# A change to a kernel

A Trainium2 kernel in raw Bass. Each change is traced through the code before it is run; then its result is given, and at the end why.

## The inputs

From the reference program:

~~~python
D_MODEL = 1024
BATCH = 1
SEQ = 1024
DEPTH = 2
N_META = 16
HEAD_DIM = 64
N_HEADS = D_MODEL // HEAD_DIM
N_A_LAYERS = DEPTH // 2
N_B_LAYERS = DEPTH - N_A_LAYERS
DECAY_LORA = 64
ICLR_LORA = 64
VRES_LORA = 32
Q_BLOCK = 128
NORM_EPS = 1e-6
GN_EPS = 64e-5
A_IN_WIDTH = 4 * D_MODEL + DECAY_LORA + ICLR_LORA
kernel_name = "yoco_rwkv7_fox_hybrid"
_drawn_inputs = setup_inputs
def setup_inputs(seed: int = 0) -> dict:
    key = jax.random.key(seed)
    ks = iter(jax.random.split(key, 40))
    D, H, NA, NB = D_MODEL, N_HEADS, N_A_LAYERS, N_B_LAYERS
    def nrm(shape, scale):
        return scale * jax.random.normal(next(ks), shape, jnp.float32)
    def unif(shape):
        return jax.random.uniform(next(ks), shape, jnp.float32, 0.05, 0.95)
    return {
        "x": nrm((BATCH, SEQ, D), 1.0),
        "meta_tokens": nrm((N_META, D), 1.0),
        "a_norm": 1.0 + nrm((NA, D), 0.1),
        "a_w_in": nrm((NA, D, A_IN_WIDTH), D ** -0.5),
        "a_shift_mu": unif((NA, A_IN_WIDTH)),
        "a_vres_down": nrm((NA - 1, D, VRES_LORA), D ** -0.5),
        "a_vres_mu": unif((NA - 1, VRES_LORA)),
        "a_vres_up": nrm((NA - 1, VRES_LORA, D), VRES_LORA ** -0.5),
        "a_vres_bias": 0.5 + nrm((NA - 1, D), 0.1),
        "a_decay_up": nrm((NA, DECAY_LORA, D), 0.5 * DECAY_LORA ** -0.5),
        "a_decay_bias": -0.5 + nrm((NA, D), 0.5),
        "a_iclr_up": nrm((NA, ICLR_LORA, D), ICLR_LORA ** -0.5),
        "a_iclr_bias": nrm((NA, D), 0.1),
        "a_k_k": 0.85 + nrm((NA, D), 0.05),
        "a_k_a": 1.0 + nrm((NA, D), 0.05),
        "a_r_k": nrm((NA, D), 0.1),
        "a_gn_w": 1.0 + nrm((NA, D), 0.1),
        "a_gn_b": nrm((NA, D), 0.02),
        "a_w_out": nrm((NA, D, D), 0.5 * D ** -0.5),
        "kv_norm": 1.0 + nrm((D,), 0.1),
        "kv_w": nrm((D, 2 * D + H), D ** -0.5),
        "kv_f_bias": 3.0 + nrm((H,), 0.5),
        "k_norm": 1.0 + nrm((HEAD_DIM,), 0.1),
        "b_norm": 1.0 + nrm((NB, D), 0.1),
        "b_w_in": nrm((NB, D, 2 * D), D ** -0.5),
        "b_q_norm": 1.0 + nrm((NB, HEAD_DIM), 0.1),
        "b_w_out": nrm((NB, D, D), 0.5 * D ** -0.5),
    }
def setup_inputs(seed=0):
    import zlib
    import numpy as np
    out = dict(_drawn_inputs(seed))
    spreads = {}
    factors = {'meta_tokens': 3.75,
     'a_decay_up': 3.6,
     'a_iclr_bias': 5.31,
     'a_k_k': 8.0,
     'a_k_a': 4.152,
     'a_gn_b': 8.0,
     'kv_norm': 4.775,
     'kv_f_bias': 2.835,
     'k_norm': 8.0,
     'b_norm': 4.862,
     'b_q_norm': 7.581}
    for name, (base, spread) in spreads.items():
        noise = np.random.default_rng([zlib.crc32(name.encode()), seed]).standard_normal(out[name].shape)
        drawn = base * np.exp(spread * noise) if base else spread * noise
        out[name] = __import__('jax').numpy.asarray(drawn.astype(out[name].dtype))
    for name, factor in factors.items():
        out[name] = (out[name] * factor).astype(out[name].dtype)
    return out
~~~

## The kernel

This version passes the check below. Parts that the changes do not touch are left out, as marked.

~~~python
from contextlib import ExitStack
import numpy as np
import concourse.bass as bass
from concourse import mybir
F32 = mybir.dt.float32
F32R = mybir.dt.float32r
BF16 = mybir.dt.bfloat16
ALU = mybir.AluOpType
ACT = mybir.ActivationFunctionType
AX = mybir.AxisListType
P = 128
D = 1024
SEQ = 1024
META = 16
T = SEQ + META
HD = 64
H = D // HD
KO = D // P
SEG = 348
TP = 3 * SEG
CH = 64
NT = 9
# ... lines 23 to 32 left out
SCALE = HD ** -0.5
(Q_MUR, Q_MUK, Q_MUV, Q_MUZ, Q_DB, Q_IB, Q_KK, Q_KA, Q_RK, Q_GW, Q_GB,
 Q_NR, Q_NK, Q_NV, Q_NZ, Q_HDB, Q_HIB, Q_NKA) = range(18)
NQ = 18
ROW_LORA, ROW_AN, ROW_KVN, ROW_BN, ROW_KN, ROW_QN, NROWS = 88, 89, 97, 105, 113, 114, 115
C_LORA = NQ * KO
C_AN, C_KVN, C_BN, C_KN, C_QN, C_NLORA = (C_LORA + 1, C_LORA + 9, C_LORA + 17, C_LORA + 25,
                                          C_LORA + 26, C_LORA + 27)
NCOLS = C_LORA + 28
class Signals:
# ... lines 43 to 48 stand in the diff
        self.up_loaded = sem("up_loaded")
        self.w_loaded0 = sem("w_loaded0")
        self.w_loaded1 = sem("w_loaded1")
# ... lines 52 to 55 left out
        self.proj_done = sem("proj_done")
# ... lines 57 to 63 stand in the diff
        self.x_evac = sem("x_evac")
        self.xt_stored = sem("xt_stored")
        self.h_sq = sem("h_sq")
        self.h_sumsq = sem("h_sumsq")
        self.h_ln = sem("h_ln")
        self.h_rstd = sem("h_rstd")
        self.xn_mul = sem("xn_mul")
        self.x_hi = sem("x_hi")
        self.x_lo = sem("x_lo")
# ... lines 73 to 131 left out
        self.s_done = sem("s_done")
# ... lines 133 to 139 stand in the diff
        self.gn_rstd = sem("gn_rstd")
# ... lines 141 to 198 left out
def build(nc, x, meta, rows, w_in, up, w_out, kv_w, f_bias, b_w_in, b_w_out, ident_d, masks_d, levels_d,
          causal_d, out):
    ctx = ExitStack()
    with ctx:
# ... lines 203 to 209 stand in the diff
        X_DONE, X_COPIED = (S.x_done0, S.x_done1), (S.x_copied0, S.x_copied1)
        H_LOADED, C_ROWS = (S.h_loaded0, S.h_loaded1), (S.c_rows0, S.c_rows1)
        xt_scr = nc.dram_tensor("xt_scr", (P, KO * TP), F32, kind="Internal").ap()
        oa_scr = nc.dram_tensor("oa_scr", (KO, P, TP), F32, kind="Internal").ap()
        ob_scr = nc.dram_tensor("ob_scr", (KO, P, SEQ), F32, kind="Internal").ap()
        c_scr = nc.dram_tensor("c_scr", (H, 2, TP), F32, kind="Internal").ap()
        ident = sb("ident", [P, P])
# ... lines 217 to 220 left out
        all_ones = sb("all_ones", [P, P])
# ... lines 222 to 225 left out
        params = sb("params", [P, NCOLS])
# ... lines 227 to 229 left out
        EPS_RMS, EPS_GN, LN_BACK = (cst[:, i:i + 1] for i in range(3))
        xh = sb("xh", [P, KO, TP], F32R)
        xl = sb("xl", [P, KO, TP], F32R)
        wr = sb("wr", [P, 2, KO, P])
        wh = sb("wh", [P, 4, KO, P], F32R)
        wl = sb("wl", [P, 4, KO, P], F32R)
# ... lines 236 to 248 left out
        ps = ctx.enter_context(nc.psum_tensor("ps", [P, 8, 512], F32))
        at = [0]
        def carve(n):
            at[0] += n
            assert at[0] <= ARENA, at[0]
            return arena[:, at[0] - n:at[0]]
# ... lines 255 to 257 left out
            return arena_b[:, at[0] - n:at[0]]
# ... lines 259 to 265 stand in the diff
        SEG_T = [(0, META + 2 * P)] + [(META + i * P, META + (i + 2) * P) for i in (2, 4, 6)]
        NSEG, SW = len(SEG_T), META + 2 * P
        reset = [carve(SW), carve(2 * P)]
        ar = carve(2 * NT * P).rearrange("p (a t) -> p a t", a=2)
        b_t, k_t, v_t = carve(3 * P), carve(3 * P), carve(3 * P)
# ... lines 271 to 287 left out
        at[0] = tiles_at
        mut_lo = carve(TP + 1)
        at[0] = front_at
        osq = [carve(TP), carve(TP)]
        at[0] = 0
# ... lines 293 to 298 left out
        at[0] = 6 * TP
# ... lines 300 to 302 left out
        at[0] = 0
# ... lines 304 to 307 left out
        G = [ps[:, 0:3, 0:SEG], ps[:, 3:6, 0:SEG]]
# ... lines 309 to 311 left out
        def param(c, n=1):
            return params[:, c:c + n]
        def q(i):
            return pp[:, i:i + 1]
        def f32(a):
# ... lines 317 to 322 stand in the diff
        N_B = N_F + 1
# ... lines 324 to 333 left out
        KSEG = [(t, i, 512 * i, min(512 * i + 512, META + (t + 1) * P)) for t in range(KO)
# ... lines 335 to 481 left out
        def _(sp_):
            sync = sp_
            for dst, src in ((ident[:, :], ident_d), (masks[:, :], masks_d), (levels[:, :], levels_d),
                             (causal_f, causal_d), (fb_in[0:H, :], f_bias)):
# ... lines 486 to 495 stand in the diff
                    if not isinstance(wait, int):
                        sync.sem_inc(S.w_asked, 1)
                sync.dma_start(wr[:, slot, :, 0:src.shape[2]], src).then_inc(W_LOADED[slot], 16)
# ... lines 499 to 510 left out
            sync.wait_ge(S.b_tilde, NSEG * KO)
# ... lines 512 to 518 stand in the diff
                    load_w(n, wo[:, :, (k - 1) * P:k * P], n % 2, n)
            for m in range(KO):
                if m >= 2:
                    sync.wait_ge(XT_LOADED[m % 2], 16 * (m // 2))
                sync.dma_start(h_t[:, m, :], xt_scr[:, m * TP:(m + 1) * TP]).then_inc(XT_LOADED[m % 2], 16)
# ... lines 524 to 533 left out
            sync.wait_ge(S.stacked, 10 * KO)
# ... lines 535 to 541 stand in the diff
                if m >= 2:
                    sync.wait_ge(S.fin_sum, m - 1)
                sync.dma_start(hres[m % 2], xt_scr[:, m * TP + META:m * TP + T]).then_inc(H_LOADED[m % 2], 16)
# ... lines 545 to 557 left out
        def _(pool):
            pool.memset(f32(ones_r[:, :]), 1.0).then_inc(S.setup_pool, 1)
            pool.memset(head_ones[:, :], 0.0).then_inc(S.setup_pool, 1)
            pool.wait_ge(S.setup_pool, 2)
            for e in range(2):
# ... lines 563 to 571 stand in the diff
                                   param(gain, KO).unsqueeze(2).to_broadcast([P, KO, width]),
                                   ALU.mult).then_inc(S.w_scaled, 1)
            def round_pool(p, s_, steps):
                F, n3 = NSEG * p + s_ + 1, NSEG * p + s_ - 3
                s1 = (s_ + 1) % NSEG
                t0, t1 = SEG_T[s1]
                n = t1 - t0
                dst = slice(3 * P - n, 3 * P)
                for st_ in steps:
# ... lines 581 to 583 left out
                    if kind == "decay":
                        pool.wait_ge(S.cumlog, F + 1)
                        pool.tensor_tensor(lw[:, 0:n], cum[:, 0:n], lw[:, 0:n], ALU.subtract).then_inc(S.cum_before, 1)
                    elif kind == "kraw":
# ... lines 588 to 590 left out
                        pool.tensor_tensor(kr[:, 0:n], kr[:, 0:n], mix[:, 0:n], ALU.mult).then_inc(S.k_new, 1)
# ... lines 592 to 596 left out
                    elif kind == "anorm":
                        pool.wait_ge(S.kk_norm, F + 1)
                        pool.wait_ge(S.kk_sumsq, F + 1)
                        pool.tensor_tensor(sq[:, 0:n], kk[:, 0:n], aa[:, 0:n], ALU.mult).then_inc(S.kk_a, 1)
                        pool.wait_ge(S.kk_a, F + 1)
                        pool.tensor_tensor(b_t[:, dst], sq[:, 0:n], cum[:, 0:n], ALU.mult).then_inc(S.b_tilde, 1)
                    elif kind == "split":
                        j, half = st_[1:]
# ... lines 605 to 613 left out
                    elif kind == "gn3":
# ... lines 615 to 618 left out
                            pool.sem_inc(S.out_free, 1)
# ... lines 620 to 626 stand in the diff
            round_pool(0, 0, round_order(0, True, False, False, True, False, False))
# ... lines 628 to 644 left out
            pool.dma_start(xt_scr, h_t.rearrange("p k t -> p (k t)")).then_inc(S.h_stored, 16)
# ... lines 646 to 651 left out
            pool.dma_start(c_scr[:, 0, :], f32(chi[0:H, :])).then_inc(S.c_stored, 16)
# ... lines 653 to 659 stand in the diff
                    pool.memset(f32(a[EXTRA, :]), 1.0).then_inc(S.setup_bp, 1)
# ... lines 661 to 682 left out
            pool.wait_ge(W_LOADED[N_BO % 2], 16 * (N_BO // 2 + 1))
# ... lines 684 to 689 left out
        def _(act):
            def split_hi(slot, loaded, scaled, hi_free, width=P, slot_hi=None):
                if scaled is None:
                    act.wait_ge(W_LOADED[slot], loaded)
                else:
                    act.wait_ge(S.w_scaled, scaled)
# ... lines 696 to 717 stand in the diff
                if after is not None:
                    act.wait_ge(S.proj_done, after)
# ... lines 720 to 731 stand in the diff
            act.wait_ge(S.shifted, 1)
            act.activation(lo[0:LORA, :], lo[0:LORA, :], ACT.Tanh).then_inc(S.lora_tanh, 1)
            def split_row(r, k):
                act.wait_ge(O_LOADED[k % 2], 16 * (KO // 2 * (r // 2) + k // 2 + 1))
                src = osq[k % 2] if r == 1 else obq[k % 2]
                act.activation(xh[:, k, 0:src.shape[1]], src, ACT.Copy).then_inc(S.x_hi, 1)
            def round_act_a(p, s_, steps):
# ... lines 739 to 745 left out
                t0, t1 = SEG_T[s1]
# ... lines 747 to 758 left out
                for st_ in steps:
# ... lines 760 to 849 left out
                    elif kind == "q":
                        n_j = len(tiles(s_))
                        act.wait_ge(S.q_done, n0 + 1)
                        act.activation(rows2[s_ % 2][:, 0:n_j, R_Q, :],
                                       ps[:, B_R[0], 0:n_j * P].rearrange("p (j t) -> p j t", t=P),
                                       ACT.Copy).then_inc(S.q_copied, 1)
# ... lines 856 to 861 left out
                    elif kind == "mm":
# ... lines 863 to 868 left out
                        act.activation(y_t[:, m0:m0 + 2 * P].rearrange("p (j c t) -> p j c t", j=2, c=2), got[:, :, :, 2, :],
                                       ACT.Copy).then_inc(S.y0_ready, 1)
                    elif kind == "gn1":
# ... lines 872 to 875 left out
                        act.activation(gsq[:, 0:g1 - g0], y_t[:, g0:g1], ACT.Square).then_inc(S.gn_sq, 1)
            act.sem_inc(S.gn_ln, 1)
# ... lines 878 to 884 stand in the diff
# ... lines 885 to 890 left out
            for s_ in range(3):
# ... lines 892 to 898 stand in the diff
            round_act_a(KO, 2, round_order(2, False, False, False, False, False))
            split_row(1, KO - 1)
            for m in range(KO):
                n = N_AO + m + 2
                if m < KO - 2:
                    split_hi(n % 2, 16 * (n // 2 + 1), None, n - 1)
# ... lines 905 to 907 left out
                act.activation(sq2[m % 2] if m else rstd, h_t[:, m, :], ACT.Square).then_inc(S.h_sq, 1)
# ... lines 909 to 915 stand in the diff
                act.activation(wh[:, (N_B + j) % 2, :, :], wr[:, (N_B + j) % 2, :, :], ACT.Copy).then_inc(S.w_hi, 1)
            def round_act(p, steps, c_next):
                first = p < 0
                for st_ in steps:
                    kind = st_[0]
                    if kind == "wsplit":
                        if p == KO - 1:
                            act.wait_ge(W_LOADED[(N_BO + 1) % 2], 16 * ((N_BO + 1) // 2 + 1))
# ... lines 924 to 932 left out
                    elif kind == "proj":
                        j, i, half = st_[1:]
# ... lines 935 to 956 left out
                    elif kind == "sumsq":
# ... lines 958 to 963 left out
                        act.activation(brs[:, i * SEG:(i + 1) * SEG], ps[:, B_G[local % 2], 0:SEG], ACT.Ln,
                                       scale=1.0 / HD, bias=EPS_RMS).then_inc(S.b_evac, 1)
# ... lines 966 to 1034 left out
                    elif kind == "scores":
                        e, g = st_[1:]
                        for i, w in enumerate(GROUPS[g]):
                            n_k, q0, n_q, _, _ = unit(w)
# ... lines 1039 to 1042 left out
                            act.activation(pt[n_ % 4][0:n_k, 0:n_q], ps[0:n_k, B_ST[i], 0:n_q], ACT.Exp,
                                           scale=SCALE).then_inc(S.p_exp, 1)
                    elif kind == "weighted":
# ... lines 1046 to 1048 left out
                        if kt == 4 * qb_ + 4:
# ... lines 1050 to 1055 left out
                            act.activation(den[b, c], ps[o, B_PV[qb_], :], ACT.Copy).then_inc(S.pv_read, 1)
# ... lines 1057 to 1065 left out
            for m in range(KO):
# ... lines 1067 to 1072 left out
                act.activation(fo[m % 2].rearrange("p (b t) c -> p b (t c)", b=2), ps[:, 4 + 2 * (m % 2):6 + 2 * (m % 2), :],
                               ACT.Copy).then_inc(S.fin_evac, 1)
        @block.vector
        def _(dve):
            def split_lo(slot, n, width=P, raw=None):
# ... lines 1078 to 1099 stand in the diff
            dve.wait_ge(S.consts_loaded, 80)
            dve.tensor_copy(causal[:, :], causal_f).then_inc(S.setup_dve, 1)
# ... lines 1102 to 1117 stand in the diff
                .then_inc(S.param_derived, 1)
            dve.tensor_scalar(param(Q_HDB * KO, 2 * KO), param(Q_DB * KO, 2 * KO), 0.5, None, ALU.mult)\
                .then_inc(S.param_derived, 1)
            dve.tensor_scalar(param(Q_NKA * KO, KO), param(Q_KA * KO, KO), -1.0, 1.0, ALU.mult, ALU.add)\
                .then_inc(S.param_derived, 1)
            dve.tensor_scalar(param(C_NLORA), param(C_LORA), -1.0, 1.0, ALU.mult, ALU.add)\
# ... lines 1124 to 1131 stand in the diff
                dve.memset(a, 1.0).then_inc(S.setup_dve, 1)
            dve.wait_ge(S.setup_dve, 11)
            dve.memset(reset[0][:, 0:1], 0.0).then_inc(S.setup_dve, 1)
            dve.memset(reset[0][:, META::CH], 0.0).then_inc(S.setup_dve, 1)
            dve.memset(reset[1][:, ::CH], 0.0).then_inc(S.setup_dve, 1)
            dve.memset(ar[:, :, 0:OFF], 0.0).then_inc(S.setup_dve, 1)
            for a in (b_t, k_t, v_t):
                dve.memset(a[:, 0:OFF], 0.0).then_inc(S.setup_dve, 1)
            dve.memset(mut_lo[:, 0:1], 0.0).then_inc(S.setup_dve, 1)
# ... lines 1141 to 1150 stand in the diff
                k = slice(4 * half, 4 * half + 4)
                if half:
# ... lines 1153 to 1158 left out
            for j in range(2):
                for half in range(2):
                    split_lo_a(0, j, half)
            dve.wait_ge(S.mu_done, 1)
# ... lines 1163 to 1169 stand in the diff
            def round_dve_a(p, s_, steps):
# ... lines 1171 to 1176 left out
                t0, t1 = SEG_T[s1]
# ... lines 1178 to 1180 left out
                def shift(out_, j, keep):
                    dve.wait_ge(S.mu_done, 4 * F + j + 2)
                    c = slice(2, n + 2) if s1 else slice(0, n)
                    dve.scalar_tensor_tensor(out_, ps[:, B_GA[(0, 1, 0, 0)[j]], c], q(keep), mut[j][:, c],
                                             ALU.mult, ALU.add).then_inc(S.shifted, 1)
# ... lines 1186 to 1347 left out
            dve.wait_ge(S.b_tilde, NSEG * KO)
# ... lines 1349 to 1355 stand in the diff
            round_dve_a(KO, 2, round_order(2, False, False, False, False, False))
            split_row(1, KO - 1)
            for m in range(KO):
                dve.wait_ge(S.proj_done, AFTER_A + N_AO + m + 1)
                dve.wait_ge(XT_LOADED[m % 2], 16 * (m // 2 + 1))
                dve.scalar_tensor_tensor(seg3(h_t[:, m, :]), GO[(N_AO + m) % 2], 0.5, seg3(h_t[:, m, :]), ALU.mult,
                                         ALU.add)\
                    .then_inc(S.res_added, 1)
# ... lines 1364 to 1377 stand in the diff
            dve.memset(vflat[0][:, :, HD:], 1.0).then_inc(S.setup_b, 1)
# ... lines 1379 to 1383 left out
            def round_dve(p, steps):
                for st_ in steps:
# ... lines 1386 to 1393 left out
                    elif kind == "proj":
                        j, i, half = st_[1:]
# ... lines 1396 to 1487 left out
        def _(pe):
            def products(group, slot, width=P, segs=3, seg=SEG, channels=range(KO)):
                for c in range(segs):
                    acc = group[0:width, c, 0:seg]
                    t = slice(c * seg, (c + 1) * seg)
                    for k in channels:
                        pe.matmul(acc, wh[:, slot, k, 0:width], xh[:, k, t], start=(k == 0), stop=False)
                        pe.matmul(acc, wl[:, slot, k, 0:width], xh[:, k, t], start=False, stop=False)
                        mm = pe.matmul(acc, wh[:, slot, k, 0:width], xl[:, k, t], start=False, stop=(k == KO - 1))
                return mm
            def over(group, lhs, src):
# ... lines 1499 to 1535 stand in the diff
                early, late = (p, s_), unit_back(p, s_, 1)
# ... lines 1537 to 1542 left out
                t0, t1 = SEG_T[s1]
# ... lines 1544 to 1556 left out
                for st_ in steps:
# ... lines 1558 to 1595 left out
                    elif kind == "amat":
# ... lines 1597 to 1605 left out
                        for a, src in enumerate((b_t, k_t)):
                            for i, (j, u) in enumerate(these):
                                for c, hc in enumerate(HALVES):
                                    l0, c0 = local_cols(u).start + c * CH, u * P + c * CH
                                    o = slice((4 * i + 2 * a) * CH, (4 * i + 2 * a + 2) * CH)
                                    for e in range(2):
                                        mm = pe.matmul(ps[hc, B_M[e], o], src[head(e), l0:l0 + CH],
                                                       ar[head(e), :, c0:c0 + CH], start=True, stop=True,
                                                       skip_group_check=True)
# ... lines 1615 to 1696 left out
                    elif kind == "wu":
# ... lines 1698 to 1702 left out
                        for x, j, e in blocks(su)[::-1]:
                            for hc in HALVES:
# ... lines 1705 to 1708 left out
                                else:
                                    mm = pe.matmul(ps[hc, B_R[1], x * P:(x + 1) * P], xs[hc, 0, x, :],
                                                   rows_l[hc, j, R_A:R_Q + 1:R_Q, head(e)], start=True, stop=True,
                                                   skip_group_check=True)
                        mm.then_inc(S.wu_done, 1)
                    elif kind == "mm":
# ... lines 1715 to 1721 left out
                        if su == 0:
                            h1 = HALVES[1]
                            for e in range(2):
# ... lines 1725 to 1727 left out
                                for a, pairs in enumerate((y0, n_0)):
                                    o = slice(META_AT + a * CH, META_AT + (a + 1) * CH)
                                    for i, (lhs, rhs) in enumerate(pairs):
                                        pe.matmul(ps[head(e), B_P, o], lhs, rhs, start=(i == 0), stop=(i == 1),
                                                  skip_group_check=True)
# ... lines 1733 to 1768 left out
                    elif kind == "y":
# ... lines 1770 to 1773 left out
                        for i in range(4):
                            c0 = (2 * u_ + 1) * P + i * CH
                            for e in range(2):
                                mm = pe.matmul(ps[head(e), B_SY, Y_AT + i * CH:Y_AT + (i + 1) * CH],
                                               st[head(e), (4 * u_ + i) % 8, :], ar[head(e), 1, c0:c0 + CH], start=True,
                                               stop=True, skip_group_check=True)
                        mm.then_inc(S.y_done, 1)
                    elif kind == "ao":
                        m, k = st_[1:]
                        if k == 0 and m == 0:
# ... lines 1784 to 1790 stand in the diff
# ... lines 1791 to 1808 left out
# ... lines 1809 to 1815 stand in the diff
# ... lines 1816 to 1819 left out
                products(GO[n % 2], n % 2).then_inc(S.proj_done, 1)
            pe.wait_ge(S.res_added, KO)
# ... lines 1822 to 1830 stand in the diff
                for i in range(3):
                    t = slice(i * SEG, (i + 1) * SEG)
                    pe.matmul(G[0][:, i, :], wh[:, N_B % 2, k, :], xh[:, k, t], start=(k == 0), stop=False)
                    pe.matmul(G[0][:, i, :], wl[:, N_B % 2, k, :], xh[:, k, t], start=False, stop=False)
# ... lines 1835 to 1837 left out
            def round_pe(p, steps):
                first = p < 0
                for st_ in steps:
# ... lines 1841 to 1849 left out
                    if kind == "proj":
# ... lines 1851 to 1854 left out
                        half = st_[3]
# ... lines 1856 to 1876 left out
                    elif kind == "smax":
# ... lines 1878 to 1880 left out
                        t, _, k0, k1 = KSEG[i]
# ... lines 1882 to 1925 left out
                    elif kind == "weighted":
                        e, g = st_[1:]
                        for w in GROUPS[g]:
                            qb_, kt = UNITS[w]
                            n_k, q0, n_q, _, _ = unit(w)
# ... lines 1931 to 1937 left out
                            pe.matmul(ps[:, B_PV[qb_], q0 - 512 * qb_:512], vflat[e][0:n_k, kt, :],
                                      pt[n_ % 4][0:n_k, 0:n_q], start=(kt == 0), stop=(kt == 4 * qb_ + 4),
                                      skip_group_check=True).then_inc(S.pv_done, 1)
# ... lines 1941 to 1946 left out
            def back(m):
# ... lines 1948 to 1950 left out
                for t in range(KO):
                    mm = pe.transpose(ps[:, 4 + 2 * (m % 2) + t // 4, (t % 4) * P:(t % 4 + 1) * P],
                                      fin[m % 2][:, t * P:(t + 1) * P], ident[:, :])
                mm.then_inc(S.fin_tr, 1)
            def bank_pair(m):
# ... lines 1956 to 1962 stand in the diff
                        mm.then_inc(S.proj_done, 1)
            back(0)
            for m in range(2, KO):
                pe.wait_ge(S.w_lo, N_BO + m + 2)
                pe.wait_ge(S.fin_sum, m - 1)
                products(bank_pair(m), (N_BO + m) % 2, P, 2, 512).then_inc(S.proj_done, 1)
                back(m - 1)
            back(KO - 1)
def kernel(**inputs):
# ... lines 1972 to 1990 left out
    ident = np.eye(P, dtype=np.float32)
# ... lines 1992 to 2010 left out
~~~

## The check

Each version is built for the chip and then run in the instruction-level simulator with its race detector on. The run must end, and the outputs must be finite and agree with the reference within bounds. A version can fail by a data race, a semaphore race, a deadlock, NaN or inf, wrong values, a read of memory that it has not written, or a refusal by the build. The simulator fills memory that was never written with NaN and refuses most reads of bytes that still belong to an earlier tile.

## Change 1, to the kernel above

~~~diff
--- before.py
+++ after.py
@@ -43,6 +43,8 @@
     def __init__(self, sem):
         self.x_loaded0 = sem("x_loaded0")
         self.x_loaded1 = sem("x_loaded1")
+        self.x_loaded2 = sem("x_loaded2")
+        self.x_loaded3 = sem("x_loaded3")
         self.rows_loaded = sem("rows_loaded")
         self.w_asked = sem("w_asked")
         self.consts_loaded = sem("consts_loaded")
@@ -57,7 +59,6 @@
         self.param_tr = sem("param_tr")
         self.param_copied = sem("param_copied")
         self.param_derived = sem("param_derived")
-        self.pads_zero = sem("pads_zero")
         self.setup_dve = sem("setup_dve")
         self.setup_pool = sem("setup_pool")
         self.x_tr = sem("x_tr")
@@ -133,7 +134,7 @@
         self.s_ready = sem("s_ready")
         self.y_done = sem("y_done")
         self.y_added = sem("y_added")
-        self.centred = sem("centred")
+        self.x_diag = sem("x_diag")
         self.gn_sq = sem("gn_sq")
         self.gn_var = sem("gn_var")
         self.gn_ln = sem("gn_ln")
@@ -203,7 +204,8 @@
         def sb(name, shape, dt=F32):
             return ctx.enter_context(nc.sbuf_tensor(name, shape, dt))
         S = Signals(lambda name: ctx.enter_context(nc.semaphore(name)))
-        X_LOADED, W_LOADED = (S.x_loaded0, S.x_loaded1), (S.w_loaded0, S.w_loaded1)
+        X_LOADED = (S.x_loaded0, S.x_loaded1, S.x_loaded2, S.x_loaded3)
+        W_LOADED = (S.w_loaded0, S.w_loaded1)
         O_LOADED, FIN_STORED = (S.o_loaded0, S.o_loaded1), (S.fin_stored0, S.fin_stored1)
         XT_LOADED = (S.xt_loaded0, S.xt_loaded1)
         P_DONE, P_MASKED = (S.p_done0, S.p_done1), (S.p_masked0, S.p_masked1)
@@ -259,7 +261,9 @@
         h_t = carve(KO * TP).rearrange("p (k t) -> p k t", k=KO)
         sq2 = [carve(TP), carve(TP)]
         rstd = carve(TP)
-        xrow = [carve(D), carve(D)]
+        xrow = [carve(D) for _ in range(NT)]
+        dump, row_stat = [carve(D), carve(D)], carve(NT)
+        diag = [carve(P if t else META) for t in range(NT)]
         prow = carve(P)
         causal_f = carve(2 * P)
         at[0] = 0
@@ -317,6 +321,12 @@
             return a.bitcast(F32)
         TILE_TOK = [META] + [P] * KO
         TILE_AT = [0] + [META + P * i for i in range(KO)]
+        STATS = ((0, 4), (4, NT))
+        PARTS_X = [(0, 4), (4, 7), (7, NT)]
+        PART_T = [(TILE_AT[a], TILE_AT[b - 1] + TILE_TOK[b - 1]) for a, b in PARTS_X]
+        N_XN = len(PARTS_X) * KO
+        N_XL = N_XN // 2
+        tmp_x = [sq2[i // 2][:, (i % 2) * TP // 2:(i % 2 + 1) * TP // 2] for i in range(4)]
         N_A = 1
         N_AO = N_A + 4 * KO
         N_F = N_AO + KO
@@ -486,10 +496,10 @@
                 sync.dma_start(dst, src).then_inc(S.consts_loaded, 16)
             sync.dma_start(prow[0:NROWS, :], rows).then_inc(S.rows_loaded, 16)
             sync.dma_start(xrow[0][0:META, :], meta).then_inc(X_LOADED[0], 16)
-            for t in range(1, NT):
-                if t >= 2:
-                    sync.wait_ge(S.x_tr, t - 1)
-                sync.dma_start(xrow[t % 2][:, :], x[(t - 1) * P:t * P, :]).then_inc(X_LOADED[t % 2], 16)
+            for t in range(2, NT, 2):
+                if t >= 4:
+                    sync.wait_ge(X_LOADED[t % 4], 16 * (t // 4))
+                sync.dma_start(xrow[t], x[(t - 1) * P:t * P, :]).then_inc(X_LOADED[t % 4], 16)
             def load_w(n, src, slot, wait):
                 if wait is not None:
                     sync.wait_ge(S.w_lo, wait)
@@ -512,7 +522,7 @@
             for k in range(KO):
                 sync.wait_ge(S.out_free, NSEG * (k + 2))
                 if k >= 2:
-                    sync.wait_ge(S.x_lo, KO + k - 1)
+                    sync.wait_ge(S.x_lo, N_XL + k - 1)
                 sync.dma_start(osq[k % 2][:, 0:T], oa_scr[k][:, 0:T]).then_inc(O_LOADED[k % 2], 16)
                 if k in (3, 4):
                     n = N_AO + k - 1
@@ -535,7 +545,7 @@
             for k in range(KO):
                 sync.wait_ge(S.ob_free, 2 * k + 3)
                 if k >= 2:
-                    sync.wait_ge(S.x_lo, 3 * KO + k - 1)
+                    sync.wait_ge(S.x_lo, N_XL + 2 * KO + k - 1)
                 sync.dma_start(obq[k % 2], ob_scr[k]).then_inc(O_LOADED[k % 2], 16)
             out_v = out.rearrange("(t p) c -> p t c", p=P)
             def load_h(m):
@@ -563,9 +573,16 @@
                 b = slice(e * HD, (e + 1) * HD)
                 pool.memset(head_ones[b, b], 1.0).then_inc(S.setup_pool, 1)
             pool.wait_ge(S.setup_pool, 4)
-            pool.wait_ge(S.x_evac, NT)
-            pool.wait_ge(S.pads_zero, 1)
+            for a in (xh, xl):
+                pool.memset(f32(a[:, :, T:TP]), 0.0).then_inc(S.setup_pool, 1)
+            pool.wait_ge(S.setup_pool, 6)
+            pool.wait_ge(S.x_evac, NT + 2)
             pool.dma_start(xt_scr, h_t.rearrange("p k t -> p (k t)")).then_inc(S.xt_stored, 16)
+            for i in range(1, N_XN, 2):
+                (t0, t1), k = PART_T[i // KO], i % KO
+                pool.wait_ge(S.x_hi, i + 1)
+                pool.tensor_tensor(xl[:, k, t0:t1], tmp_x[i % 4][:, 0:t1 - t0], f32(xh[:, k, t0:t1]), ALU.subtract)\
+                    .then_inc(S.setup_pool, 1)
             def scale_w(slot, gain, loaded, width=P):
                 pool.wait_ge(W_LOADED[slot], loaded)
                 pool.tensor_tensor(wr[:, slot, :, 0:width], wr[:, slot, :, 0:width],
@@ -620,7 +637,7 @@
                         pool.wait_ge(S.out_ready, n3 + 1 + NSEG)
                         pool.dma_start(oa_scr[pair][:, g0:g1], y_t[:, g0:g1]).then_inc(S.out_stored, 16)
             pool.wait_ge(S.xt_stored, 16)
-            pool.wait_ge(S.x_lo, KO)
+            pool.wait_ge(S.x_lo, N_XL)
             pool.wait_ge(S.shifted, 1)
             pool.sem_inc(S.out_free, NSEG)
             round_pool(0, -1, FRONT_ONLY)
@@ -653,7 +670,7 @@
             pool.wait_ge(S.c_stored, 16)
             pool.dma_start(c_scr[:, 1, :], f32(clo[0:H, :])).then_inc(S.c_stored, 16)
             pool.wait_ge(S.h_stored, 16)
-            pool.wait_ge(S.x_lo, 3 * KO)
+            pool.wait_ge(S.x_lo, N_XL + 2 * KO)
             pool.wait_ge(S.w_scaled, 4)
             for e in range(2):
                 for a in (kb2[e], qb2[e], qc2[e]):
@@ -696,22 +713,13 @@
                 if hi_free is not None:
                     act.wait_ge(S.proj_done, hi_free + AFTER_A)
                 act.activation(wh[:, slot if slot_hi is None else slot_hi, :, 0:width], wr[:, slot, :, 0:width], ACT.Copy).then_inc(S.w_hi, 1)
-            def normalise(r):
-                if r == 0:
-                    for k in range(KO):
-                        if k >= 2:
-                            act.wait_ge(S.h_sumsq, k - 1)
-                        act.wait_ge(S.x_evac, NT)
-                        act.wait_ge(S.pads_zero, 1)
-                        act.activation(sq2[k % 2], h_t[:, k, :], ACT.Square).then_inc(S.h_sq, 1)
-                    split_hi(0, 16, None, None, slot_hi=3)
-                act.wait_ge(S.h_sumsq, KO + r)
-                act.wait_ge(S.setup_dve, 3)
+            def normalise():
+                act.wait_ge(S.h_sumsq, len(PARTS_X) + 1)
                 act.activation(seg3(rstd), G[0], ACT.Ln, scale=1.0 / D, bias=EPS_RMS).then_inc(S.h_ln, 1)
-                act.wait_ge(S.h_ln, r + 1)
+                act.wait_ge(S.h_ln, 3)
                 act.activation(rstd, rstd, ACT.Exp, scale=-0.5).then_inc(S.h_rstd, 1)
                 for k in range(KO):
-                    act.wait_ge(S.xn_mul, KO * r + k + 1)
+                    act.wait_ge(S.xn_mul, N_XN + k + 1)
                     act.activation(xh[:, k, :], sq2[k % 2], ACT.Copy).then_inc(S.x_hi, 1)
             def split_a(q_, j, half, after):
                 act.wait_ge(W_LOADED[(N_A + j) % 2], 32 * q_ + 16 * ((N_A + j) // 2 + 1))
@@ -720,12 +728,42 @@
                 k = slice(4 * half, 4 * half + 4)
                 act.activation(wh[:, j, k, :], wr[:, (N_A + j) % 2, k, :], ACT.Copy)\
                     .then_inc(S.w_hi if half else S.w_half, 1)
-            normalise(0)
-            for j in range(2):
-                for half in range(2):
-                    split_a(0, j, half, None)
+            def load_x(t):
+                act.dma_start(xrow[t], x[(t - 1) * P:t * P, :]).then_inc(X_LOADED[t % 4], 16)
+            load_x(1)
+            load_x(3)
+            act.wait_ge(S.setup_dve, 3)
+            act.wait_ge(S.x_evac, 2)
+            act.preload_act_table_set("natural_log")
+            for g, (a, b) in enumerate(STATS):
+                for t in range(a, b):
+                    n = TILE_TOK[t]
+                    act.wait_ge(X_LOADED[t % 4], 16 * (t // 4 + 1))
+                    if t >= 2:
+                        act.wait_ge(S.h_sq, t - 1)
+                    act.activation(dump[t % 2][0:n, :], xrow[t][0:n, :], ACT.Square, accum_out=row_stat[0:n, t:t + 1])\
+                        .then_inc(S.h_sq, 1)
+                    if t in (1, 3):
+                        load_x(t + 4)
+                act.wait_ge(S.h_sq, b)
+                act.activation(row_stat[:, a:b], row_stat[:, a:b], ACT.Ln, scale=1.0 / D, bias=EPS_RMS)\
+                    .then_inc(S.h_ln, 1)
+                act.wait_ge(S.h_ln, g + 1)
+                act.activation(row_stat[:, a:b], row_stat[:, a:b], ACT.Exp, scale=-0.5).then_inc(S.h_rstd, 1)
+                if g == 0:
+                    act.preload_act_table_set("natural_log")
+            split_hi(0, 16, None, None, slot_hi=3)
+            for c, (t0, t1) in enumerate(PART_T):
+                for k in range(KO):
+                    i = c * KO + k
+                    act.wait_ge(S.xn_mul, i + 1)
+                    act.activation(xh[:, k, t0:t1], tmp_x[i % 4][:, 0:t1 - t0], ACT.Copy).then_inc(S.x_hi, 1)
+                if c < 2:
+                    for half in range(2):
+                        split_a(0, c, half, None)
             act.wait_ge(S.xt_stored, 16)
-            act.wait_ge(S.x_lo, KO)
+            act.wait_ge(S.x_lo, N_XL)
+            act.wait_ge(S.setup_pool, 6 + N_XL)
             act.dma_start(upall, up).then_inc(S.up_loaded, 16)
             act.wait_ge(S.proj_done, 1)
             act.activation(seg3(mut_lo[:, 1:]), G[0], ACT.Copy, scale=param(C_LORA)).then_inc(S.mu_done, 1)
@@ -878,7 +916,7 @@
             for j in range(2, 4):
                 for half in range(2):
                     split_a(0, j, half, None)
-            act.wait_ge(S.setup_dve, 24)
+            act.wait_ge(S.setup_dve, 25)
             round_act_a(0, -1, FRONT_ONLY)
             round_act_a(0, 0, round_order(0, True, False, False, True, False, False))
             round_act_a(0, 1, round_order(1, True, True, False, True, False, False))
@@ -892,7 +930,7 @@
                 round_act_a(KO - 1, s_, round_order(s_, True, True, True, True, False))
             for n in (N_AO, N_AO + 1):
                 split_hi(n % 2, 16 * (n // 2 + 1), None, N_AO)
-            act.wait_ge(S.setup_dve, 26)
+            act.wait_ge(S.setup_dve, 27)
             round_act_a(KO - 1, NSEG - 1, last_round_order())
             round_act_a(KO, 0, round_order(0, False, True, True, False, False))
             round_act_a(KO, 1, tail_order())
@@ -909,7 +947,7 @@
             n = N_F
             split_hi(n % 2, None, 1, n - 1, H)
             split_hi((N_B + 0) % 2, None, 2, N_B - 2)
-            normalise(1)
+            normalise()
             def split_b(p, j):
                 act.wait_ge(S.w_scaled, 4 * p + 6 + j)
                 act.wait_ge(S.b_done, NCH * p + (15, 20, 25, 31)[j])
@@ -1078,22 +1116,37 @@
                 dve.wait_ge(S.w_hi, n + 1)
                 dve.tensor_tensor(wl[:, slot, :, 0:width], wr[:, slot if raw is None else raw, :, 0:width],
                                   f32(wh[:, slot, :, 0:width]), ALU.subtract).then_inc(S.w_lo, 1)
-            def normalise(r):
-                dve.wait_ge(S.h_rstd, r + 1)
+            def normalise():
+                dve.wait_ge(S.h_rstd, 3)
                 def lo(k):
-                    dve.wait_ge(S.x_hi, 2 * KO * r + k + 1)
+                    dve.wait_ge(S.x_hi, N_XN + KO + k + 1)
                     dve.tensor_tensor(xl[:, k, :], sq2[k % 2], f32(xh[:, k, :]), ALU.subtract).then_inc(S.x_lo, 1)
                 for k in range(KO):
                     if k >= 2:
                         lo(k - 2)
-                        dve.wait_ge(S.x_lo, 2 * KO * r + k - 1)
-                    if r == 0:
-                        dve.scalar_tensor_tensor(sq2[k % 2], h_t[:, k, :], param(C_AN + k), rstd, ALU.mult, ALU.mult)\
-                            .then_inc(S.xn_mul, 1)
-                    else:
-                        dve.tensor_tensor(sq2[k % 2], h_t[:, k, :], rstd, ALU.mult).then_inc(S.xn_mul, 1)
+                        dve.wait_ge(S.x_lo, N_XL + KO + k - 1)
+                    dve.tensor_tensor(sq2[k % 2], h_t[:, k, :], rstd, ALU.mult).then_inc(S.xn_mul, 1)
                 lo(KO - 2)
                 lo(KO - 1)
+            def row_diag(t):
+                n = TILE_TOK[t]
+                dve.tensor_scalar(diag[t][0:n, 0:n], ident[0:n, 0:n], row_stat[0:n, t:t + 1], None, ALU.mult)\
+                    .then_inc(S.x_diag, 1)
+            def x_normed(i):
+                c, k = i // KO, i % KO
+                t0, t1 = PART_T[c]
+                dve.wait_ge(S.h_sumsq, c + 1)
+                if i >= 4 and i % 2:
+                    dve.wait_ge(S.setup_pool, 6 + (i - 4) // 2 + 1)
+                elif i >= 4:
+                    dve.wait_ge(S.x_lo, (i - 4) // 2 + 1)
+                dve.scalar_tensor_tensor(tmp_x[i % 4][:, 0:t1 - t0], h_t[:, k, t0:t1], param(C_AN + k),
+                                         ps[:, 4 + c, 0:t1 - t0], ALU.mult, ALU.mult).then_inc(S.xn_mul, 1)
+            def x_low(i):
+                (t0, t1), k = PART_T[i // KO], i % KO
+                dve.wait_ge(S.x_hi, i + 1)
+                dve.tensor_tensor(xl[:, k, t0:t1], tmp_x[i % 4][:, 0:t1 - t0], f32(xh[:, k, t0:t1]), ALU.subtract)\
+                    .then_inc(S.x_lo, 1)
             for i, val in enumerate((RMS_EPS, GN_EPS, 0.5 * float(np.log(LN_SCALE)), 0.0)):
                 dve.memset(cst[:, i:i + 1], val).then_inc(S.setup_dve, 1)
             dve.memset(all_ones[:, :], 1.0).then_inc(S.setup_dve, 1)
@@ -1102,16 +1155,11 @@
             dve.tensor_copy(identb[:, :], ident[:, :]).then_inc(S.setup_dve, 1)
             for a in (identc, identf):
                 dve.tensor_tensor(a[:, :], ident[:, 0:CH], ident[:, CH:], ALU.add).then_inc(S.setup_dve, 1)
-            dve.memset(h_t[:, :, T:TP], 0.0).then_inc(S.pads_zero, 1)
-            for t in range(NT):
-                dve.wait_ge(S.x_tr, t + 1)
-                g, n = 2 * (t % 2), TILE_TOK[t]
-                dve.tensor_copy(h_t[:, :, TILE_AT[t]:TILE_AT[t] + n],
-                                ps[:, g:g + 2, :].rearrange("p b (k t) -> p (b k) t", k=4)[:, :, 0:n])\
-                    .then_inc(S.x_evac, 1)
+            dve.memset(h_t[:, :, T:TP], 0.0).then_inc(S.x_evac, 1)
+            dve.memset(row_stat, 1.0).then_inc(S.x_evac, 1)
             dve.wait_ge(S.param_tr, 1)
-            dve.tensor_copy(params[:, 0:ROW_LORA], ps[:, 6, 0:ROW_LORA]).then_inc(S.param_copied, 1)
-            dve.tensor_copy(params[:, C_LORA:C_LORA + NROWS - ROW_LORA], ps[:, 6, ROW_LORA:NROWS])\
+            dve.tensor_copy(params[:, 0:ROW_LORA], ps[:, 7, 0:ROW_LORA]).then_inc(S.param_copied, 1)
+            dve.tensor_copy(params[:, C_LORA:C_LORA + NROWS - ROW_LORA], ps[:, 7, ROW_LORA:NROWS])\
                 .then_inc(S.param_copied, 1)
             dve.wait_ge(S.param_copied, 2)
             dve.tensor_scalar(param(Q_NR * KO, 4 * KO), param(Q_MUR * KO, 4 * KO), -1.0, 1.0, ALU.mult, ALU.add)\
@@ -1124,8 +1172,32 @@
                 .then_inc(S.param_derived, 1)
             dve.memset(f32(wl[:, 1, 0, 0:1]), 0.0).then_inc(S.w_lo, 1)
             dve.wait_ge(S.w_lo, 1)
+            for t in range(NT):
+                dve.wait_ge(S.x_tr, t + 1)
+                g, n = 2 * (t % 2), TILE_TOK[t]
+                dve.tensor_copy(h_t[:, :, TILE_AT[t]:TILE_AT[t] + n],
+                                ps[:, g:g + 2, :].rearrange("p b (k t) -> p (b k) t", k=4)[:, :, 0:n])\
+                    .then_inc(S.x_evac, 1)
+                if t == 3:
+                    dve.wait_ge(S.h_rstd, 1)
+                    for u in range(4):
+                        row_diag(u)
+                if t == 6:
+                    for i in range(4):
+                        x_normed(i)
+            dve.wait_ge(S.h_rstd, 2)
+            for t in range(4, NT):
+                row_diag(t)
             split_lo(3, 0, raw=0)
-            normalise(0)
+            for i in range(4, N_XN):
+                if i % 2 == 0:
+                    x_low(i - 4)
+                x_normed(i)
+            x_low(N_XN - 4)
+            x_low(N_XN - 2)
+            dve.wait_ge(S.xt_stored, 16)
+            dve.wait_ge(S.x_lo, N_XL)
+            dve.wait_ge(S.setup_pool, 6 + N_XL)
             dve.wait_ge(S.xt_stored, 16)
             dve.wait_ge(S.x_lo, KO)
             for a in reset:
@@ -1141,10 +1213,9 @@
             dve.memset(pc[:, 0:1], 1.0).then_inc(S.setup_dve, 1)
             for a in mut:
                 dve.memset(a[:, 0:1], 0.0).then_inc(S.setup_dve, 1)
-            dve.wait_ge(S.setup_pool, 4)
             dve.scalar_tensor_tensor(centre, head_ones[:, :], -1.0 / HD, ident[:, :], ALU.mult, ALU.add)\
-                .then_inc(S.centred, 1)
-            dve.wait_ge(S.setup_dve, 24)
+                .then_inc(S.setup_dve, 1)
+            dve.wait_ge(S.setup_dve, 25)
             dve.sem_inc(S.gn_scaled, 1)
             dve.sem_inc(S.out_ready, NSEG)
             def split_lo_a(q_, j, half):
@@ -1163,7 +1234,7 @@
             dve.scalar_tensor_tensor(seg3(lo), G[0], param(C_NLORA), seg3(mut_lo[:, 0:TP]), ALU.mult, ALU.add)\
                 .then_inc(S.shifted, 1)
             def split_row(r, k):
-                dve.wait_ge(S.x_hi, KO * r + k + 1)
+                dve.wait_ge(S.x_hi, N_XN + KO * (r - 1) + k + 1)
                 src = osq[k % 2] if r == 1 else obq[k % 2]
                 dve.tensor_tensor(xl[:, k, 0:src.shape[1]], src, f32(xh[:, k, 0:src.shape[1]]), ALU.subtract)\
                     .then_inc(S.x_lo, 1)
@@ -1349,7 +1420,7 @@
             dve.wait_ge(S.z_gate, NSEG * KO)
             for a in osq:
                 dve.memset(a[:, T:TP], 0.0).then_inc(S.setup_dve, 1)
-            dve.wait_ge(S.setup_dve, 26)
+            dve.wait_ge(S.setup_dve, 27)
             round_dve_a(KO - 1, NSEG - 1, last_round_order())
             round_dve_a(KO, 0, round_order(0, False, True, True, False, False))
             round_dve_a(KO, 1, tail_order())
@@ -1364,14 +1435,14 @@
                 if m + 2 < KO:
                     split_lo((N_AO + m) % 2, N_AO + m + 2)
                 if m:
-                    dve.wait_ge(S.h_sq, KO + m + 1)
+                    dve.wait_ge(S.h_sq, NT + m + 1)
                     if m > 1:
                         dve.wait_ge(S.h_acc, m - 1)
                     dve.tensor_tensor(rstd, rstd, sq2[m % 2], ALU.add).then_inc(S.h_acc, 1)
             split_lo(N_F % 2, N_F, H)
             split_lo(N_B % 2, N_B)
-            normalise(1)
-            dve.wait_ge(S.x_lo, 3 * KO)
+            normalise()
+            dve.wait_ge(S.x_lo, N_XL + 2 * KO)
             dve.wait_ge(S.proj_done, AFTER_A + N_F + 1)
             g = G[N_F % 2]
             dve.tensor_scalar(seg3(f_in[0:H, :]), g[0:H], fb_in[0:H, :], None, ALU.add).then_inc(S.f_logit, 1)
@@ -1499,37 +1570,45 @@
                 for c in range(3):
                     mm = pe.matmul(group[:, c, :], lhs, src[:, c * SEG:(c + 1) * SEG], start=True, stop=True)
                 return mm
-            def sum_squares(r):
-                for k in range(KO):
-                    pe.wait_ge(S.h_sq, KO * r + k + 1)
-                    for c in range(3):
-                        mm = pe.matmul(G[0][:, c, :], all_ones[:, :], sq2[k % 2][:, c * SEG:(c + 1) * SEG],
-                                       start=(k == 0), stop=(k == KO - 1))
-                    mm.then_inc(S.h_sumsq, 1)
             pe.wait_ge(S.consts_loaded, 80)
+            pe.wait_ge(S.rows_loaded, 16)
+            pe.transpose(ps[:, 7, 0:NROWS], prow[0:NROWS, :], ident[0:NROWS, 0:NROWS]).then_inc(S.param_tr, 1)
+            def spread(c):
+                a, b = PARTS_X[c]
+                pe.wait_ge(S.x_diag, 4 if c == 0 else NT)
+                for t in range(a, b):
+                    n, t0 = TILE_TOK[t], TILE_AT[t] - TILE_AT[a]
+                    mm = pe.matmul(ps[:, 4 + c, t0:t0 + n], all_ones[0:n, :], diag[t][0:n, 0:n], start=True, stop=True,
+                                   skip_group_check=True)
+                mm.then_inc(S.h_sumsq, 1)
+            pe.wait_ge(S.setup_dve, 9)
             for t in range(NT):
-                pe.wait_ge(X_LOADED[t % 2], 16 * (t // 2 + 1))
+                pe.wait_ge(X_LOADED[t % 4], 16 * (t // 4 + 1))
                 if t >= 2:
-                    pe.wait_ge(S.x_evac, t - 1)
+                    pe.wait_ge(S.x_evac, t + 1)
                 n = TILE_TOK[t]
                 for k in range(KO):
                     mm = pe.transpose(ps[:, 2 * (t % 2) + k // 4, (k % 4) * P:(k % 4) * P + n],
-                                      xrow[t % 2][0:n, k * P:(k + 1) * P], ident[0:n, 0:n])
+                                      xrow[t][0:n, k * P:(k + 1) * P], ident[0:n, 0:n])
                 mm.then_inc(S.x_tr, 1)
-            pe.wait_ge(S.rows_loaded, 16)
-            pe.transpose(ps[:, 6, 0:NROWS], prow[0:NROWS, :], ident[0:NROWS, 0:NROWS]).then_inc(S.param_tr, 1)
-            pe.wait_ge(S.x_evac, NT)
-            pe.wait_ge(S.setup_dve, 9)
-            sum_squares(0)
+                if t == 5:
+                    spread(0)
+            spread(1)
+            spread(2)
             pe.wait_ge(S.w_lo, 2)
-            pe.wait_ge(S.h_rstd, 1)
-            for k in range(KO):
-                pe.wait_ge(S.x_lo, k + 1)
-                mm = products(G[0], 3, channels=[k])
+            pe.wait_ge(S.x_evac, NT + 2)
+            pe.wait_ge(S.setup_pool, 6)
+            for c in range(3):
+                pe.wait_ge(S.x_lo, KO // 2 * (c + 1))
+                pe.wait_ge(S.setup_pool, 6 + KO // 2 * (c + 1))
+                t = slice(c * SEG, (c + 1) * SEG)
+                for k in range(KO):
+                    pe.matmul(G[0][:, c, :], wh[:, 3, k, :], xh[:, k, t], start=(k == 0), stop=False)
+                    pe.matmul(G[0][:, c, :], wl[:, 3, k, :], xh[:, k, t], start=False, stop=False)
+                    mm = pe.matmul(G[0][:, c, :], wh[:, 3, k, :], xl[:, k, t], start=False, stop=(k == KO - 1))
             mm.then_inc(S.proj_done, 1)
             pe.wait_ge(S.lora_tanh, 1)
-            pe.wait_ge(S.setup_pool, 4)
-            pe.wait_ge(S.centred, 1)
+            pe.wait_ge(S.setup_dve, 25)
             def round_pe_a(p, s_, steps):
                 F, n0 = NSEG * p + s_ + 1, NSEG * p + s_
                 n1, n2 = n0 - 1, n0 - 2
@@ -1784,7 +1863,7 @@
                             pe.wait_ge(S.w_lo, N_AO + 3)
                             pe.wait_ge(S.rp_ready, NSEG * KO)
                             pe.wait_ge(S.y0_ready, NSEG * KO)
-                        pe.wait_ge(S.x_lo, KO + k + 1)
+                        pe.wait_ge(S.x_lo, N_XL + k + 1)
                         products(GO[(N_AO + m) % 2], (N_AO + m) % 2, channels=[k])
                     elif kind == "gn2":
                         g0, g1 = SEG_T[(s_ - 2) % NSEG]
@@ -1809,7 +1888,7 @@
             round_pe_a(KO, 1, tail_order())
             round_pe_a(KO, 2, round_order(2, False, False, False, False, False))
             pe.wait_ge(S.gn_rstd, NSEG * KO)
-            pe.wait_ge(S.x_lo, 2 * KO)
+            pe.wait_ge(S.x_lo, N_XL + KO)
             for n in (N_AO, N_AO + 1):
                 products(GO[n % 2], n % 2, channels=[KO - 1]).then_inc(S.proj_done, 1)
             for m in range(2, KO):
@@ -1822,9 +1901,9 @@
             pe.wait_ge(S.h_acc, KO - 1)
             over(G[0], all_ones[:, :], rstd).then_inc(S.h_sumsq, 1)
             pe.wait_ge(S.w_lo, N_B + 2)
-            pe.wait_ge(S.h_ln, 2)
+            pe.wait_ge(S.h_ln, 3)
             for k in range(KO):
-                pe.wait_ge(S.x_lo, 2 * KO + k + 1)
+                pe.wait_ge(S.x_lo, N_XL + KO + k + 1)
                 mm = products(G[N_F % 2], N_F % 2, H, channels=[k])
                 if k == KO - 1:
                     mm.then_inc(S.proj_done, 1)
@@ -1956,7 +2035,7 @@
                 return ps[:, 2 * (m % 2):2 * (m % 2) + 2, :]
             pe.wait_ge(S.w_lo, N_BO + 3)
             for k in range(KO):
-                pe.wait_ge(S.x_lo, 3 * KO + k + 1)
+                pe.wait_ge(S.x_lo, N_XL + 2 * KO + k + 1)
                 for m in range(2):
                     mm = products(bank_pair(m), (N_BO + m) % 2, P, 2, 512, channels=[k])
                     if k == KO - 1:
~~~

### Trace

1. Hunks in order.
 - Signals: `x_loaded2`, `x_loaded3` and `x_diag` added; `pads_zero` and `centred` gone.
 - Arena: `xrow` becomes nine tiles; `dump`, `row_stat`, `diag` are new. New constants `STATS`, `PARTS_X`, `PART_T`, N_XN=24, N_XL=12, `tmp_x`.
 - Sync: loads even x tiles; x_lo thresholds rebased.
 - Pool: pad memsets of xh/xl, x_evac wait 11, twelve odd-index subtractions into xl, counted on setup_pool.
 - Act: odd x loads, Square with `accum_out`, Ln/Exp on `row_stat`, casts into xh by part, the split_a calls moved inside.
 - DVE: `row_diag`, `x_normed`, `x_low`; params from bank 7; centre counts on setup_dve, 24→25 and 26→27.
 - PE: `spread` into banks 4..6, reordered transposes, first projection by segment.

2. X loads. Sync issues t=0 and 4 on X_LOADED[0], with t=4 after a wait for 16 and t=8 after 32; t=2 and t=6 go on X_LOADED[2], the latter after 16. Act issues 1 and 3, then 5 after its wait X_LOADED[1]≥16, and 7 after X_LOADED[3]≥16. A DMA completes out of order, so could two share one semaphore in flight? Each second issue follows the full previous count. All nine `xrow` tiles are distinct, so the removed `x_tr` wait protected a reuse that no longer exists.

3. Row statistics. `dve.memset(row_stat, 1.0)` is x_evac's second increment, and Act waits `S.x_evac, 2`. Tile 0 writes only partitions 0..15 of column 0, so Ln over all partitions reads 1.0 below them. `dump[t % 2]` is reused at t=2 after h_sq≥1, and at t=8 after h_sq≥7. Ln waits h_sq≥4, then ≥9; Exp waits h_ln≥1, then 2. Ln needs its bias: setup_dve≥3 covers cst. Column groups 0..3 and 4..8 are disjoint, so DVE reading group 0 does not meet Act's group 1 writes. The Trainium skill gives ACTIVATE an accumulator output that sums fp32 results along the free dimension. For the `preload_act_table_set` name, the Trainium skill does not say; nothing printed decides it.

4. Diagonals and spread. `diag[t][0:n,0:n]` is ident times row_stat, read after h_rstd 1 or 2. The matmul has K=n, M=128 and gives rstd of token j in column j on every partition. Part 0 spans 16+3·128=400 columns, part 1 384, part 2 256; each fits 512. Repeated start=True in one bank clears bits only, and nothing accumulates there.

5. Does the DVE/PE interleave deadlock? PE t=2 waits x_evac≥3 (two memsets plus tile 0), t=4 waits 5, t=5 waits 6. DVE after tile 3 waits h_rstd 1, which Act reaches from loads alone, then gives x_diag=4. PE after t=5 runs spread(0). DVE tile 6 then needs x_tr 7, issued after spread(0), and `x_normed(0..3)` waits h_sumsq 1. After tile 8 DVE waits h_rstd 2, which needs only Act, loads and DVE's earlier memsets. No cycle.

6. Is h_t visible to x_normed on the same DVE? h_sumsq≥1 follows PE's x_evac≥6, so tiles 0..3 landed. h_sumsq≥2 follows x_evac≥9, so tiles 4..6 landed. h_sumsq≥3 follows x_diag≥9; row_diag(8) stands after tile 8's evacuation in DVE's strict FIFO. `param(C_AN + k)` was copied and waited for by `param_copied, 2`.

7. tmp_x rotation. Slot width is 522, above 400. For i=4, x_low(0) gives x_lo 1, and the wait asks (0)//2+1=1. For i=5 the wait is setup_pool≥7, the Pool op for i=1, which itself waited x_hi≥2, so Act's read is done too. For i=12: x_low(0,2,4,6,8) gives 5, asked 5. For i=23: 6+9+1=16; Pool's tenth op is i=19, the same slot 3. The tail runs x_low(20) and x_low(22), total 12. Pool: 4+2 memsets, then 12 gives 18, the value asked.

8. Act between parts. After part 0, split_a(0,0) needs W_LOADED[1]≥16. After part 1, split_a(0,1) needs W_LOADED[0]≥32, a reload of slot 0. Does it hang on DVE? `split_lo(3, 0, raw=0)` stands before the i=4 loop and needs only w_hi 1, given before the casts. The load's own wait is in left-out lines. Its `wh` slots 0 and 1 are not slot 3, which the first projection reads.

9. First projection. Segment 0 (0..348) lies in part 0: x_lo≥4, setup_pool≥10. Segment 1 ends at 696, below 784: 8 and 14. Segment 2 needs all parts plus columns 1040..1043, zeroed before setup_pool 6. Could banks 0..2 still be read by DVE? `pe.wait_ge(S.x_evac, NT + 2)` closes the bank conflict. DVE at that time reads banks 4..6.

10. Arena reuse. Before reset, mut and the rest overwrite the old region, DVE has h_sumsq 3 (diag read), all x_tr (xrow read by PE), h_rstd 2 (Act reads), xt_stored 16, x_lo 12 and setup_pool 18 (Pool reads of sq2). The leftover `x_lo, KO` wait is weaker and harmless. Act waits the same three before writing mut_lo. The carve reaches 8352+2088+1044+9216+2048+9+1040+384=24181 words; ARENA is left out, so the sum cannot be compared.

11. Removed waits. `centred` becomes setup_dve's extra count: PE asks 25, and centre's head_ones need is met by setup_pool 18. `pads_zero` is covered by x_evac 11 for the h_t store.

12. Later counters. h_sq starts at 9, asked NT+m+1. h_sumsq is 3 then 4, asked 4. h_ln and h_rstd become 3, asked 3. xn_mul asks 24+k+1. x_hi: split_row r=1 asks 24+k+1, normalise 32+k+1, r=3 asks 40+k+1. x_lo: 12, 20, 28, then 36; split-row loads, PE and Pool thresholds match.

13. Operands. x_normed has one PSUM tensor; Pool operands are SBUF only. Act and DVE outputs to xh and xl keep F32R. Padding by `f32(...)` memset follows the form used for ones_r.

14. Forecast. No fault was found in ordering, counts or values. The riskiest new access is DVE's rewrite of an odd `tmp_x` slot while Pool may still read it, closed by `dve.wait_ge(S.setup_pool, 6 + (i - 4) // 2 + 1)`. Remaining doubt is the unseen ARENA size and the table preload name; the version should pass.

Verdict before the run: it passes the check (chance of passing: 82 in 100).

### Result

The version passed the check.

## Why change 1 passed

A near version failed with a data race:

~~~text
RaceCondition: Serialization hazard (Pool instruction with Q7 core 0 writing SBUF partitions 64-79 then Pool instruction with Q7 core 4 writing SBUF partitions 64-79): the earlier instruction is Pool instruction #8 and engine Pool is only synchronized with Pool instructions through #6 when the current instruction issues; two Q7 cores both reading, or both writing, the same 16 SBUF partitions at the same time can corrupt data and hang the Pool engine (seen on trn2 hardware). Make the Pool engine wait for the earlier instruction's completion before it issues the current one.
Earlier instruction:
[cut]
~~~

From that version to this one:

~~~diff
--- before.py
+++ after.py
@@ -263,6 +263,6 @@
         rstd = carve(TP)
         xrow = [carve(D) for _ in range(NT)]
-        dump, row_stat = carve(D), carve(NT)
-        diag = [carve(P) for _ in range(NT)]
+        dump, row_stat = [carve(D), carve(D)], carve(NT)
+        diag = [carve(P if t else META) for t in range(NT)]
         prow = carve(P)
         causal_f = carve(2 * P)
@@ -573,4 +573,5 @@
                 b = slice(e * HD, (e + 1) * HD)
                 pool.memset(head_ones[b, b], 1.0).then_inc(S.setup_pool, 1)
+            pool.wait_ge(S.setup_pool, 4)
             for a in (xh, xl):
                 pool.memset(f32(a[:, :, T:TP]), 0.0).then_inc(S.setup_pool, 1)
@@ -739,5 +740,7 @@
                     n = TILE_TOK[t]
                     act.wait_ge(X_LOADED[t % 4], 16 * (t // 4 + 1))
-                    act.activation(dump[0:n, :], xrow[t][0:n, :], ACT.Square, accum_out=row_stat[0:n, t:t + 1])\
+                    if t >= 2:
+                        act.wait_ge(S.h_sq, t - 1)
+                    act.activation(dump[t % 2][0:n, :], xrow[t][0:n, :], ACT.Square, accum_out=row_stat[0:n, t:t + 1])\
                         .then_inc(S.h_sq, 1)
                     if t in (1, 3):
~~~

The easiest place to break is Pool's new pad clearing. The `head_ones` loop runs `pool.memset(head_ones[b, b], 1.0)` on `b = slice(e * HD, (e + 1) * HD)`; for e=1 it starts at partition 64, so Q7 core 0 writes partitions 64-79. The new `pool.memset(f32(a[:, :, T:TP]), 0.0)` starts at partition 0, so core 4 writes 64-79. The tensors differ, but the cores' partitions overlap.

`pool.wait_ge(S.setup_pool, 4)` before those memsets holds them until both `head_ones` writes complete. The near version lacked it there. Its message names cores 0 and 4, partitions 64-79, with Pool synchronized only through #6. Earlier instruction #8 is likely the e=1 memset, since `pool.wait_ge(S.setup_pool, 2)` covers only the first two memsets; the later one is likely the first pad memset. The near version's other edits concern `dump` and `diag`, which Pool does not touch.

The deciding rule comes from the message: two Q7 cores must not both write the same 16 partitions at once. The GPSIMD page adds that consecutive Pool instructions are no barrier between cores. The kernel before the change had this wait too, after the same loop.

The trace in hindsight. The forecast was right, but no step tested the Q7 core overlap. Step 7 only counts "4+2 memsets", and step 14 names the `tmp_x` rewrite as the riskiest access. That count and its closing line are correct.

Step 5 is false in "which Act reaches from loads alone": Act also has `act.wait_ge(S.setup_dve, 3)` and `act.wait_ge(S.x_evac, 2)`. DVE gives both before its tile loop, so there is still no cycle.

Steps 8 and 10 left the load's wait and ARENA open, and step 3 the preload name. The pass settles that the build has room, accepts the name and does not hang. Step 6 leans on DVE's FIFO order for tile 8's evacuation; the run raised no race, but chip timing is not run.

To carry over. When a full-height Pool instruction is added after one that starts at a nonzero partition, map each operand's partitions to Q7 cores from its own start, and check for a completion wait between them even when the tensors differ.
